# A change to a kernel

A Trainium2 kernel in Tile. Each change is traced through the code before it is run; then its result is given, and at the end why.

## The inputs

From the reference program:

~~~python
D_MODEL = 1024
BATCH = 1
SEQ = 256
DEPTH = 2
MEM_LEN = 256
EPS = 1e-6
D_FF = 2816
CONV_WIDTH = 3
CONV_CH = D_MODEL // 2
SWA_HEADS = 8
SWA_KV_HEADS = 2
SWA_HEAD_DIM = 64
WINDOW = 128
MOBA_HEADS = 8
MOBA_KV_HEADS = 4
MOBA_HEAD_DIM = D_MODEL // MOBA_HEADS
MOBA_BLOCK = 256
MOBA_TOPK = 3
MOBA_Q_CHUNK = 16
REL_BUCKETS = 32
REL_MAX_DIST = 128
REL_HEADS = SWA_HEADS
XA_HEADS = 4
XA_HEAD_DIM = 128
XA_W = XA_HEADS * XA_HEAD_DIM
N_EVEN = (DEPTH + 1) // 2
N_ODD = DEPTH // 2
SWA_Q_W = SWA_HEADS * SWA_HEAD_DIM
SWA_KV_W = SWA_KV_HEADS * SWA_HEAD_DIM
EVEN_IN = 3 * CONV_CH + SWA_Q_W + 2 * SWA_KV_W
EVEN_MIX = CONV_CH + SWA_Q_W
MOBA_Q_W = MOBA_HEADS * MOBA_HEAD_DIM
MOBA_KV_W = MOBA_KV_HEADS * MOBA_HEAD_DIM
ODD_IN = MOBA_Q_W + 2 * MOBA_KV_W
kernel_name = 'hybrid_shortconv_swa_moba_macaron'
_drawn_inputs = setup_inputs
def setup_inputs(seed: int = 0) -> dict:
    key = jax.random.key(seed)
    ks = jax.random.split(key, 32)
    f32 = jnp.float32
    def w(k, shape, fan_in):
        return jax.random.normal(k, shape, f32) * fan_in ** -0.5
    def gain(k, shape):
        return 1.0 + 0.02 * jax.random.normal(k, shape, f32)
    return {
        'x': jax.random.normal(ks[0], (BATCH, SEQ, D_MODEL), f32),
        'mem': jax.random.normal(ks[1], (BATCH, MEM_LEN, D_MODEL), f32),
        'ffn1_norm': gain(ks[2], (DEPTH, D_MODEL)),
        'ffn1_w_gate': w(ks[3], (DEPTH, D_MODEL, D_FF), D_MODEL),
        'ffn1_w_up': w(ks[4], (DEPTH, D_MODEL, D_FF), D_MODEL),
        'ffn1_w_down': w(ks[5], (DEPTH, D_FF, D_MODEL), D_FF),
        'mix_norm': gain(ks[6], (DEPTH, D_MODEL)),
        'ev_w_in': w(ks[7], (N_EVEN, D_MODEL, EVEN_IN), D_MODEL),
        'ev_conv_w': w(ks[8], (N_EVEN, CONV_WIDTH, CONV_CH), CONV_WIDTH),
        'ev_sinks': 0.5 * jax.random.normal(ks[9], (N_EVEN, SWA_HEADS), f32),
        'ev_w_out': w(ks[10], (N_EVEN, EVEN_MIX, D_MODEL), EVEN_MIX),
        'od_w_in': w(ks[11], (N_ODD, D_MODEL, ODD_IN), D_MODEL),
        'od_w_out': w(ks[12], (N_ODD, MOBA_Q_W, D_MODEL), MOBA_Q_W),
        'rel_bias': 0.2 * jax.random.normal(ks[13], (REL_BUCKETS, REL_HEADS), f32),
        'xa_norm': gain(ks[14], (DEPTH, D_MODEL)),
        'xa_w_q': w(ks[15], (DEPTH, D_MODEL, XA_W), D_MODEL),
        'xa_w_kv': w(ks[16], (DEPTH, D_MODEL, 2 * XA_W), D_MODEL),
        'xa_w_o': w(ks[17], (DEPTH, XA_W, D_MODEL), XA_W),
        'mem_norm': gain(ks[18], (D_MODEL,)),
        'ffn2_norm': gain(ks[19], (DEPTH, D_MODEL)),
        'ffn2_w_gate': w(ks[20], (DEPTH, D_MODEL, D_FF), D_MODEL),
        'ffn2_w_up': w(ks[21], (DEPTH, D_MODEL, D_FF), D_MODEL),
        'ffn2_w_down': w(ks[22], (DEPTH, D_FF, D_MODEL), D_FF),
        'final_norm': gain(ks[23], (D_MODEL,)),
    }
def setup_inputs(seed=0):
    import zlib
    import numpy as np
    out = dict(_drawn_inputs(seed))
    spreads = {}
    factors = {'ffn1_norm': 4.157,
     'ev_sinks': 5.402,
     'xa_norm': 8.0,
     'mem_norm': 8.0,
     'ffn2_norm': 6.158,
     'final_norm': 2.901}
    for name, (base, spread) in spreads.items():
        noise = np.random.default_rng([zlib.crc32(name.encode()), seed]).standard_normal(out[name].shape)
        drawn = base * np.exp(spread * noise) if base else spread * noise
        out[name] = __import__('jax').numpy.asarray(drawn.astype(out[name].dtype))
    for name, factor in factors.items():
        out[name] = (out[name] * factor).astype(out[name].dtype)
    return out
~~~

## The kernel

This version passes the check below.

~~~python
import heapq
import math
from collections import deque
from contextlib import ExitStack
from itertools import chain
import numpy as np
import concourse.bacc as bacc
import concourse.bass as bass
import concourse.tile as tile
from concourse import mybir
from concourse.bass_utils import run_bass_kernel_spmd
from concourse.masks import make_identity
F32 = mybir.dt.float32
F32R = mybir.dt.float32r
AF = mybir.ActivationFunctionType
ALU = mybir.AluOpType
AX = mybir.AxisListType
PSUM = bass.MemoryType.PSUM
DRAM = bass.MemoryType.DRAM
P = 128
D = 1024
KT = D // P
S = 256
FF = 2816
FT = FF // P
DEPTH = 2
EPS = 1e-6
NEG = -1e30
BUCKETS = 32
MAX_DIST = 128
WINDOW = 128
XA, EARLY_XA, EARLY_OD = 3, 3, 5
WARM = 9
BLK = 8
CHUNK = 16
NTILES = 4 * (2 * KT * FT + FT * KT) + KT * 18 + KT * KT + KT * 16 + KT * KT + 2 * (KT * 12 + 4 * KT)
NORMS = ["ffn1_norm", "mix_norm", "xa_norm", "ffn2_norm"]
VCOL = {(n, l): (i * DEPTH + l) * KT for i, n in enumerate(NORMS) for l in range(DEPTH)}
VCOL["mem_norm"] = len(NORMS) * DEPTH * KT
VCOL["conv"] = VCOL["mem_norm"] + KT
NVEC = VCOL["conv"] + 3 * 4
class Stream:
    AHEAD_BLOCKS = 4
    AHEAD_CHUNKS = 3
    BUFS = 5
    def __init__(self, nc, pool, src):
        self.nc, self.pool, self.src = nc, pool, src
        self.order = []
        self.raw, self.split = {}, {}
        self.n_loaded = self.n_split = 0
        self.due = deque()
        self.n_due = 0
        self.fine = False
    def load(self, cuts=(0, CHUNK)):
        c = self.n_loaded
        t = self.raw[c] = self.pool.tile([P, CHUNK * P], F32, name="raw", bufs=4)
        self.n_loaded += 1
        for i, j in zip(cuts, cuts[1:]):
            self.nc.sync.dma_start(t[:, i * P:j * P], self.src[c][:, i * P:j * P])
            yield
    def _load_to(self, n):
        while self.n_loaded < min(n, NTILES // CHUNK):
            for _ in self.load():
                pass
    def _due_to(self, n):
        while self.n_due < min(n, NTILES // BLK):
            self.due.append(self.n_due)
            self.n_due += 1
    def fill(self, cuts=None):
        if not self.due:
            return
        cuts = cuts or ((0, BLK // 2, BLK) if self.fine else (0, BLK))
        b = self.due.popleft()
        c, o = divmod(b * BLK, CHUNK)
        self._load_to(c + 1)
        raw = self.raw[c][:, o * P:(o + BLK) * P]
        hi = self.pool.tile([P, BLK * P], F32R, name="whi", bufs=self.BUFS)
        lo = self.pool.tile([P, BLK * P], F32R, name="wlo", bufs=self.BUFS)
        for i, j in zip(cuts, cuts[1:]):
            at = slice(i * P, j * P)
            self.nc.scalar.activation(hi[:, at], raw[:, at], AF.Copy)
            self.nc.vector.tensor_tensor(lo[:, at], raw[:, at], hi[:, at].bitcast(F32), op=ALU.subtract)
        self.split[b] = (hi, lo)
        self.split.pop(b - self.BUFS, None)
        self.n_split = b + 1
    def flush(self):
        while self.due:
            self.fill()
    def take(self, name, layer, row, col, n=1):
        i = len(self.order)
        for k in range(n):
            self.order.append((name, layer, row, col + k * P, 1) if n == 1 else
                              (name, layer, row, col + k % 2 * 2 * P + k // 2, 2))
        b, o = divmod(i, BLK)
        assert o + n <= BLK and n in (1, 4)
        self._load_to(b * BLK // CHUNK + 1 + self.AHEAD_CHUNKS)
        self._due_to(b + 1 + self.AHEAD_BLOCKS)
        while self.n_split <= b:
            self.fill()
        hi, lo = self.split[b]
        return hi[:, o * P:(o + n) * P], lo[:, o * P:(o + n) * P]
class Order:
    def __init__(self):
        self.t = 0.0
        self.tasks = []
        self.n = 0
    def after(self, delay, fn, cost):
        heapq.heappush(self.tasks, (self.t + delay, self.n, fn, cost))
        self.n += 1
    def run(self, fillers):
        fillers = deque(fillers)
        while self.tasks or fillers:
            if self.tasks and self.tasks[0][0] <= self.t:
                self._task()
                continue
            ready = fillers[0][0]() if fillers else math.inf
            if ready <= self.t or (fillers and not self.tasks):
                _, fn, cost = fillers.popleft()
                self.t = max(self.t, ready if ready < math.inf else self.t)
                self.t += cost
                fn()
            elif self.tasks and self.tasks[0][0] <= ready:
                self.t = self.tasks[0][0]
                self._task()
            else:
                self.t = ready
    def _task(self):
        _, _, fn, cost = heapq.heappop(self.tasks)
        self.t += cost
        fn()
def always():
    return 0.0
def paired(t):
    return t.rearrange("p (b a) -> p a b", b=2)
def halves(t):
    return t.rearrange("p (b a) -> p b a", b=2)
def unpaired(ps):
    return ps.rearrange("p (a b) -> p b a", b=2)
class Split:
    def __init__(self, t):
        v = t.rearrange("p (b m a) -> p b m a", b=2, m=2)
        self.v, self.hi, self.lo = v, v[:, :, 0], v[:, :, 1]
        self.both = paired(t)
        self.high, self.low = self.both[:, :P], self.both[:, P:]
def build(nc, tc, ctx, a):
    consts = ctx.enter_context(tc.tile_pool(name="consts", bufs=1))
    wpool = ctx.enter_context(tc.tile_pool(name="wpool", bufs=1))
    act = ctx.enter_context(tc.tile_pool(name="act", bufs=1))
    psum = ctx.enter_context(tc.tile_pool(name="psum", bufs=1, space=PSUM))
    dram = ctx.enter_context(tc.tile_pool(name="dram", bufs=1, space=DRAM))
    def acc_tile():
        return psum.tile([P, 512], F32, name="acc", bufs=4)
    def sc_tile():
        return psum.tile([P, 512], F32, name="sc", bufs=2)
    def tr_tile():
        return psum.tile([P, 512], F32, name="tr", bufs=2)
    def w1():
        return act.tile([P, S], F32, name="w1", bufs=8)
    def w2():
        return act.tile([P, 512], F32, name="w2", bufs=6)
    x = consts.tile([P, KT, S], F32, name="x")
    vecs = consts.tile([P, NVEC], F32, name="vecs")
    ws = Stream(nc, wpool, a["w"])
    nc.scalar.dma_start(vecs, a["vecs"])
    pieces = chain(ws.load((0, 3, 9, CHUNK)), ws.load((0, 8, CHUNK)))
    for k, n in ((0, 1), (1, 1), (2, 2), (4, 2), (6, 2)):
        nc.sync.dma_start(x[:, k:k + n], a["xT"][:, k:k + n])
        next(pieces)
    ws._load_to(ws.AHEAD_CHUNKS)
    ident = consts.tile([P, P], F32, name="ident")
    make_identity(nc, ident)
    ones = consts.tile([P, 1], F32, name="ones")
    nc.gpsimd.memset(ones, 1.0)
    mhalf = consts.tile([P, 2], F32, name="mhalf")
    nc.gpsimd.memset(mhalf, -0.5)
    warm = act.tile([P, 2], F32, name="ms", bufs=2)
    nc.scalar.activation(warm, mhalf, AF.Silu)
    pt = tr_tile()
    for _ in range(WARM):
        nc.tensor.matmul(pt[:, :P], ident, ident, start=True, stop=True)
    pe = Order()
    def col(key, k):
        c = VCOL[key] + k
        return vecs[:, c:c + 1]
    class Normed:
        pass
    def new_normed(key, name, n_bufs, keep=False):
        n = Normed()
        n.key = key
        n.x = [None] * KT
        n.name, n.n_bufs = name, n_bufs
        n.acc = None
        n.ready = False
        n.waiting = []
        n.keep = keep
        return n
    def normed_tile(n, k, src):
        g = col(n.key, k)
        n.x[k] = x2 = Split(act.tile([P, 2 * S], F32R, name=n.name, bufs=n.n_bufs))
        nc.scalar.activation(x2.hi, halves(src), AF.Copy, scale=g)
        nc.vector.scalar_tensor_tensor(x2.lo, halves(src), g, x2.hi.bitcast(F32), op0=ALU.mult, op1=ALU.subtract)
        if not n.ready:
            squares(n, k, src)
    def squares(n, k, src):
        if k == 0:
            n.acc = act.tile([P, S], F32, name="sqacc", bufs=2)
            nc.gpsimd.tensor_tensor(n.acc, src, src, op=ALU.mult)
            return
        sq = act.tile([P, S], F32, name="sq", bufs=2)
        if k < KT - 1:
            nc.gpsimd.tensor_tensor(sq, src, src, op=ALU.mult)
            nc.gpsimd.tensor_tensor(n.acc, n.acc, sq, op=ALU.add)
        else:
            nc.scalar.activation(sq, src, AF.Square)
            nc.vector.tensor_tensor(n.acc, n.acc, sq, op=ALU.add)
    def norm_scale(n, delay=2300):
        def sums():
            pt = tr_tile()
            for t in range(2):
                nc.tensor.matmul(pt[:, t:t + 1], n.acc[:, t * P:(t + 1) * P], ones, start=True, stop=True)
            ms = act.tile([P, 2], F32, name="ms", bufs=2)
            nc.vector.tensor_scalar(ms, pt[:, :2], 1.0 / D, EPS, op0=ALU.mult, op1=ALU.add)
            n.rcol = act.tile([P, 2], F32, name="rcolm" if n.keep else "rcol", bufs=1 if n.keep else 2)
            nc.gpsimd.tensor_tensor(n.rcol, ms, mhalf, op=ALU.pow)
            pe.after(1700, spread, 120)
        def spread():
            pt = tr_tile()
            for t in range(2):
                nc.tensor.transpose(pt[:, t * P:(t + 1) * P], n.rcol[:, t:t + 1].to_broadcast([P, P]), ident)
            n.rbc = act.tile([P, S], F32, name="rbcm" if n.keep else "rbc", bufs=1 if n.keep else 2)
            nc.scalar.activation(n.rbc, pt[:, :S], AF.Copy)
            n.ready = True
            ws.fine = False
            for fn in n.waiting:
                fn()
            n.waiting = []
        pe.after(delay, sums, 250)
    def when_scaled(n, fn):
        if n.ready:
            fn()
        else:
            n.waiting.append(fn)
    def mm(ps, w, x2, start, stop):
        nc.tensor.matmul(ps, w[0], x2.both, start=start, stop=False)
        nc.tensor.matmul(ps[:, :S], w[1], x2.high, start=False, stop=stop)
    def mm_narrow(ps, w, x2, start, stop):
        nc.tensor.matmul(ps[:, :S], w[0], x2.high, start=start, stop=False)
        nc.tensor.matmul(ps[:, :S], w[0], x2.low, start=False, stop=False)
        nc.tensor.matmul(ps[:, :S], w[1], x2.high, start=False, stop=stop)
    def join(out, ps):
        nc.scalar.activation(halves(out), unpaired(ps[:, S:]), AF.Copy)
        nc.vector.tensor_tensor(halves(out), unpaired(ps[:, :S]), halves(out), op=ALU.add)
        return out
    def group(name, layer, c, n, evac):
        cell = []
        def part(ks):
            def go():
                if ks[0] == 0:
                    cell.append(acc_tile())
                ps = cell[0]
                for k in ks:
                    mm_narrow(ps, ws.take(name, layer, k * P, c), n.x[k], k == 0, k == KT - 1)
                if ks[-1] == KT - 1:
                    src = unpaired(ps[:, :S])
                    if not n.ready:
                        src = halves(w1())
                        nc.scalar.activation(src, unpaired(ps[:, :S]), AF.Copy)
                    when_scaled(n, lambda: evac(src))
            return always, go, len(ks) * 327
        return [part(range(4)), part(range(4, 8))]
    def group_tok(name, layer, c, n, evac):
        ps = []
        def part(ks):
            def go():
                if ks[0] == 0:
                    ps.extend(acc_tile() for _ in range(2))
                for k in ks:
                    wh, wl = (paired(w) for w in ws.take(name, layer, k * P, c, 4))
                    for t in range(2):
                        xh, xl = (n.x[k].v[:, t, h] for h in range(2))
                        nc.tensor.matmul(ps[t], xh, wh, start=k == 0, stop=False)
                        nc.tensor.matmul(ps[t], xh, wl, start=False, stop=False)
                        nc.tensor.matmul(ps[t], xl, wh, start=False, stop=k == KT - 1)
                if ks[-1] == KT - 1:
                    when_scaled(n, lambda: evac(ps))
            return always, go, len(ks) * 1300
        return [part(range(k, k + 2)) for k in range(0, KT, 2)]
    def add_to_x(j, part, nxt):
        nc.vector.tensor_tensor(halves(x[:, j]), part, halves(x[:, j]), op=ALU.add)
        normed_tile(nxt, j, x[:, j])
    def split_tile(src):
        x2 = Split(act.tile([P, 2 * S], F32R, name="h", bufs=FT))
        nc.scalar.activation(x2.hi, halves(src), AF.Copy)
        nc.vector.tensor_tensor(x2.lo, halves(src), x2.hi.bitcast(F32), op=ALU.subtract)
        return x2
    def to_tokens(out):
        def go():
            for u in range(2):
                for c in range(2):
                    pt = tr_tile()
                    for k in range(4):
                        nc.tensor.transpose(pt[:, k * P:(k + 1) * P], x[:, 4 * c + k, u * P:(u + 1) * P], ident)
                    nc.scalar.activation(out[:, u, c * 512:(c + 1) * 512], pt, AF.Copy)
        return go
    def ffn(which, layer, n, nxt, first=False, last=False):
        h = [None] * FT
        cur = {}
        def gates():
            for f in range(3):
                cur[f, 0] = acc_tile()
            for k in range(KT):
                for f in range(3):
                    w = ws.take(f"{which}_w_gate", layer, k * P, f * P)
                    mm(cur[f, 0], w, n.x[k], k == 0, k == KT - 1)
            for f in range(3):
                cur[f, 0] = join(w1(), cur[f, 0])
        def gate_up(f, part, ks):
            def go():
                if ks[0] == 0:
                    cur[f, part] = acc_tile()
                ps = cur[f, part]
                w = f"{which}_w_{'up' if part else 'gate'}"
                for k in ks:
                    mm(ps, ws.take(w, layer, k * P, f * P), n.x[k], k == 0, k == KT - 1)
                if ks[-1] == KT - 1:
                    cur[f, part] = join(w1(), ps)
                    if part == 1:
                        when_scaled(n, lambda: evac(f, cur[f, 0], cur[f, 1]))
            return always, go, len(ks) * 327
        def evac(f, g, u):
            nc.vector.tensor_tensor(g, g, n.rbc, op=ALU.mult)
            nc.scalar.activation(g, g, AF.Silu)
            ws.fill()
            nc.vector.tensor_tensor(u, g, u, op=ALU.mult)
            ws.fill()
            h[f] = split_tile(u)
            ws.flush()
        def down(j):
            def go():
                ps = acc_tile()
                ws.fine = j == KT - 1
                for k in range(FT):
                    w = ws.take(f"{which}_w_down", layer, k * P, j * P)
                    (mm_narrow if ws.fine else mm)(ps, w, h[k], k == 0, k == FT - 1)
                t = w1()
                part = unpaired(ps[:, :S]) if ws.fine else halves(join(t, ps))
                nc.vector.scalar_tensor_tensor(halves(t), part, 0.5, halves(n.rbc), op0=ALU.mult, op1=ALU.mult)
                add_to_x(j, halves(t), nxt)
                ws.flush()
            return always, go, FT * 327
        def down_tok():
            late = 2 * (ws.BUFS - 1)
            half_r = act.tile([P, 2], F32, name="half_r", bufs=1)
            pe.after(30000, lambda: nc.vector.tensor_scalar(half_r, n.rcol, 0.5, None, op0=ALU.mult), 0)
            pss, got, mean = {}, {}, [EPS, EPS]
            def part(fs, *regions):
                c = regions[0][1] // 512
                def go():
                    for f in fs:
                        if (f, c) not in got:
                            got[f, c] = ws.take(f"{which}_w_down", layer, f * P, c * 512, 4)
                        for reg in regions:
                            u, c0, c1 = reg
                            if f == 0:
                                pss[reg] = (sc_tile if c == 1 and c1 - c0 == 512 else acc_tile)()[:, :c1 - c0]
                            ps = pss[reg]
                            wh, wl = (paired(w)[:, (c0 - c * 512) // 2:(c1 - c * 512) // 2] for w in got[f, c])
                            hh, hl = (h[f].v[:, u, m] for m in range(2))
                            nc.tensor.matmul(ps, hh, wh, start=f == 0, stop=False)
                            nc.tensor.matmul(ps, hh, wl, start=False, stop=False)
                            nc.tensor.matmul(ps, hl, wh, start=False, stop=f == FT - 1)
                    if fs[-1] == FT - 1:
                        for u, c0, c1 in regions:
                            evac_tok(u, slice(c0, c1), pss[u, c0, c1])
                return always, go, sum(len(fs) * (c1 - c0) * 654 // 512 for _, c0, c1 in regions)
            def evac_tok(u, at, ps):
                y = xtok[:, u, at]
                nc.vector.scalar_tensor_tensor(y, ps, half_r[:, u:u + 1], y, op0=ALU.mult, op1=ALU.add)
                ss = act.tile([P, 1], F32, name="ss", bufs=2)
                nc.scalar.activation(w2()[:, :at.stop - at.start], y, AF.Square, accum_out=ss)
                ms = act.tile([P, 1], F32, name="mean", bufs=4)
                nc.vector.tensor_scalar(ms, ss, 1.0 / D, mean[u], op0=ALU.mult, op1=ALU.add)
                mean[u] = ms
                if at.stop < D:
                    nc.gpsimd.tensor_tensor(y, y, gfin[:, at], op=ALU.mult)
                    return
                r = act.tile([P, 1], F32, name="rcol", bufs=2)
                nc.gpsimd.tensor_tensor(r, ms, mhalf[:, 0:1], op=ALU.pow)
                out = a["out"][u * P:(u + 1) * P]
                nc.scalar.activation(xtok[:, u, :512], xtok[:, u, :512], AF.Copy, scale=r)
                nc.scalar.dma_start(out[:, :512], xtok[:, u, :512])
                nc.vector.scalar_tensor_tensor(y, y, r, gfin[:, at], op0=ALU.mult, op1=ALU.mult)
                if at.start > 512:
                    y = xtok[:, u, 512:at.start]
                    nc.vector.tensor_scalar(y, y, r, None, op0=ALU.mult)
                nc.sync.dma_start(out[:, 512:], xtok[:, u, 512:])
            end = range(FT - late, FT)
            right = ((0, 512, D), (1, 512, 768), (1, 768, D))
            return [part(range(i, i + 2), (0, 0, 512), (1, 0, 512)) for i in range(0, FT, 2)] + [
                part(range(FT - late), *right)] + [part(end, reg) for reg in right]
        norm_scale(n)
        parts = (range(4), range(4, KT))
        ups = [(always, gates, 3 * KT * 327)] if first else []
        ups += [gate_up(f, part, ks) for f in range(FT) for part in range(2) for ks in parts
                if not (first and part == 0 and f < 3)]
        if last:
            xtok = act.tile([P, 2, D], F32, name="bias", bufs=1)
            gfin = act.tile([P, D], F32, name="kT", bufs=2)
            src = a["final_norm"]
            nc.sync.dma_start(gfin, bass.AP(tensor=src.tensor, offset=src.offset, ap=[[0, P], [1, D]]))
            pe.after(20000, to_tokens(xtok), 2000)
        pe.run(ups + (down_tok() if last else [down(j) for j in range(KT)]))
    def softmax(ps, spans, bias, sink):
        pr = w2()
        m = act.tile([P, 2], F32, name="m", bufs=4)
        neg = act.tile([P, 2], F32, name="neg", bufs=4)
        den = act.tile([P, 2], F32, name="den", bufs=4)
        inv = act.tile([P, 2], F32, name="inv", bufs=4)
        if bias is None:
            nc.vector.tensor_reduce(neg, ps.rearrange("p (t k) -> p t k", t=2), axis=AX.X, op=ALU.max, negate=True)
            src = ps
        else:
            for t, (a0, a1) in enumerate(spans):
                nc.vector.tensor_tensor_reduce(pr[:, a0:a1], ps[:, a0:a1], bias[:, 0 if t else P:], 1.0,
                                               NEG if sink is None else sink, ALU.add, ALU.max, m[:, t:t + 1])
            nc.vector.tensor_scalar(neg, m, -1.0, None, op0=ALU.mult)
            src = pr
        for t, (a0, a1) in enumerate(spans):
            nc.scalar.activation(pr[:, a0:a1], src[:, a0:a1], AF.Exp, bias=neg[:, t:t + 1], accum_out=den[:, t:t + 1])
        if sink is not None:
            es = act.tile([P, 2], F32, name="es", bufs=4)
            nc.scalar.activation(es, neg, AF.Exp, bias=sink)
            ws.fill()
            nc.vector.tensor_tensor(den, den, es, op=ALU.add)
        else:
            ws.fill()
        nc.vector.reciprocal(inv, den)
        for t, (a0, a1) in enumerate(spans):
            nc.vector.tensor_scalar(pr[:, a0:a1], pr[:, a0:a1], inv[:, t:t + 1], None, op0=ALU.mult)
        return pr
    CAUSAL = ((0, P), (P, 3 * P))
    FULL = ((0, S), (S, 2 * S))
    def scores(q, k, causal):
        ps = sc_tile()
        if causal:
            nc.tensor.matmul(ps[:, :P], q[:, :P], k[:, :P], start=True, stop=True)
            nc.tensor.matmul(ps[:, P:3 * P], q[:, P:], k, start=True, stop=True)
        else:
            for t in range(2):
                nc.tensor.matmul(ps[:, t * S:(t + 1) * S], q[:, t * P:(t + 1) * P], k, start=True, stop=True)
        return ps
    def turn(pr, causal):
        pt = tr_tile()
        blocks = ((0, 0), (1, 1), (2, 2)) if causal else ((0, 0), (1, 2), (2, 1), (3, 3))
        for to, at in blocks:
            nc.tensor.transpose(pt[:, to * P:(to + 1) * P], pr[:, at * P:(at + 1) * P], ident)
        n = len(blocks) * P
        out = w2()
        nc.scalar.activation(out[:, :n], pt[:, :n], AF.Copy)
        return out
    def weigh(out, v, pT, causal):
        nc.tensor.matmul(out, v(0), pT[:, :S], start=True, stop=False)
        if causal:
            nc.tensor.matmul(out[:, P:], v(1), pT[:, S:3 * P], start=False, stop=True)
        else:
            nc.tensor.matmul(out, v(1), pT[:, S:], start=False, stop=True)
    def attend(heads, done, causal, values=always):
        n = len(heads)
        state = {}
        def go_scores():
            pss = [scores(q, k, causal) for q, k, *_ in heads]
            state["p"] = [softmax(ps if not causal else ps[:, :3 * P], CAUSAL if causal else FULL, b, s)
                          for ps, (_, _, _, b, s, _) in zip(pss, heads)]
            pe.after(2600 + 1500 * n, go_turn, 250 * n)
        def go_turn():
            state["pT"] = [turn(p, causal) for p in state["p"]]
            pe.after(700 + 300 * n, go_weigh, 700 * n)
        def go_weigh():
            if values() == math.inf:
                pe.after(1500, go_weigh, 0)
                return
            out = tr_tile()[:, :S]
            for pT, (_, _, v, _, _, (r0, r1)) in zip(state["pT"], heads):
                weigh(out[r0:r1], v, pT, causal)
            done(split_tile(out))
            ws.flush()
        pe.after(900, go_scores, 660 * n if causal else 900 * n)
    def out_proj(name, layer, o, nxt, early):
        n_k = len(o)
        fillers = []
        for js, cut in ((range(0, 4), early), (range(4, 8), n_k)):
            ps = {}
            for part in (range(0, cut), range(cut, n_k)):
                if not part:
                    continue
                for j in js:
                    def ready(part=part):
                        got = [o[k] for k in part]
                        return math.inf if any(g is None for g in got) else max(g[1] for g in got)
                    def go(j=j, part=part, ps=ps):
                        if part[0] == 0:
                            ps[j] = acc_tile()
                        for k in part:
                            mm_narrow(ps[j], ws.take(name, layer, k * P, j * P), o[k][0], k == 0, k == n_k - 1)
                        if part[-1] == n_k - 1:
                            add_to_x(j, unpaired(ps[j][:, :S]), nxt)
                            ws.flush()
                    fillers.append((ready, go, len(part) * 327))
        return fillers
    line = dram.tile([2, 8, 384], F32, name="line")
    dists = dram.tile([2, P, 8, 384], F32, name="dists")
    def make_bias():
        tab = consts.tile([BUCKETS + 1, 8], F32, name="tab")
        nc.gpsimd.dma_start(tab[:BUCKETS], a["rel_bias"])
        nc.gpsimd.memset(tab[BUCKETS:BUCKETS + 1], NEG)
        sinks = consts.tile([P, 8], F32, name="sinks")
        nc.gpsimd.dma_start(sinks, bass.AP(tensor=a["ev_sinks"].tensor, offset=a["ev_sinks"].offset, ap=[[0, P], [1, 8]]))
        oh = act.tile([BUCKETS + 1, 768], F32, name="bias", bufs=1)
        nc.gpsimd.dma_start(oh, a["onehot"])
        by = act.tile([8, 768], F32, name="kT", bufs=2)
        for h in range(2):
            pt = tr_tile()
            nc.tensor.matmul(pt[:8, :384], tab, oh[:, h * 384:(h + 1) * 384], start=True, stop=True)
            nc.vector.tensor_copy(by[:, h * 384:(h + 1) * 384], pt[:8, :384])
        nc.gpsimd.dma_start(line.rearrange("w h i -> h w i"), by.rearrange("h (w i) -> h w i", w=2))
        for i in range(2):
            nc.gpsimd.dma_start(dists[i], bass.AP(tensor=line.tensor, offset=line.offset + i * 8 * 384,
                                                  ap=[[0, P], [1, 8 * 384]]).rearrange("p (h i) -> p h i", h=8))
        return sinks
    def load_bias(which):
        t = act.tile([P, 8, 256], F32, name="bias", bufs=1)
        nc.gpsimd.dma_start(t, bass.AP(tensor=dists.tensor, offset=dists.offset + which * P * 8 * 384 + 127,
                                       ap=[[8 * 384 - 1, P], [384, 8], [1, 256]]))
        return t
    def k_groups(name, layer, c, n, kT, n_heads):
        def evac(h):
            return lambda t: nc.vector.tensor_tensor(halves(kT[:, h]), t, halves(n.rbc), op=ALU.mult)
        return [f for h in range(n_heads) for f in group(name, layer, c + h * P, n, evac(h))]
    made = set()
    def v_group(name, layer, c, n, v):
        def evac(pss):
            for t, ps in enumerate(pss):
                nc.scalar.activation(v[:, t], ps, AF.Copy, scale=n.rcol[:, t:t + 1])
            made.add(id(v))
        return group_tok(name, layer, c, n, evac)
    def kv_tiles():
        return (act.tile([P, 4, S], F32, name="kT", bufs=2), act.tile([P, 2, 512], F32, name="v", bufs=2))
    def collector(o, i):
        def done(t):
            o[i] = (t, pe.t + 900)
        return done
    def even_mixer(n, nxt, bias, sinks, extra):
        kT = act.tile([P, S], F32, name="kev", bufs=1)
        v = act.tile([P, 2, P], F32, name="vev", bufs=1)
        o = [None] * 8
        def evac_k(t):
            nc.vector.tensor_tensor(halves(kT), t, halves(n.rbc), op=ALU.mult)
        def evac_v(t):
            vT = w1()
            nc.vector.tensor_tensor(halves(vT), t, halves(n.rbc), op=ALU.mult)
            def go():
                pt = tr_tile()
                for i in range(2):
                    nc.tensor.transpose(pt[:, i * P:(i + 1) * P], vT[:, i * P:(i + 1) * P], ident)
                nc.scalar.activation(v.rearrange("p t d -> p (t d)"), pt[:, :S], AF.Copy)
            pe.after(800, go, 150)
        def evac_q(i):
            def fn(t):
                q = act.tile([P, S], F32, name="q", bufs=3)
                nc.vector.scalar_tensor_tensor(halves(q), t, 64 ** -0.5, halves(n.rbc), op0=ALU.mult, op1=ALU.mult)
                heads = []
                for s in range(2):
                    r = (64 * s, 64 * s + 64)
                    h = i + 4 * s
                    heads.append((q[r[0]:r[1]], kT[r[0]:r[1]], lambda t, r=r: v[:, t, r[0]:r[1]], bias[:, h],
                                  sinks[:, h:h + 1], r))
                attend(heads, collector(o, 4 + i), True)
            return fn
        conv = {}
        def evac_c(c):
            def fn(t):
                conv[c] = act.tile([P, S], F32, name="cg", bufs=2)
                nc.vector.tensor_tensor(halves(conv[c]), t, halves(n.rbc), op=ALU.mult)
            return fn
        def evac_u(c):
            def fn(t):
                u = w1()
                nc.vector.tensor_tensor(halves(u), t, halves(n.rbc), op=ALU.mult)
                cv = act.tile([P, S + 2], F32, name="cv", bufs=2)
                nc.gpsimd.memset(cv[:, :2], 0.0)
                nc.gpsimd.tensor_tensor(cv[:, 2:], u, conv[c], op=ALU.mult)
                conv[c] = cv
            return fn
        def evac_b(c):
            def fn(t):
                cv = conv[c]
                taps = [col("conv", j * 4 + c) for j in range(3)]
                b = w1()
                nc.vector.tensor_tensor(halves(b), t, halves(n.rbc), op=ALU.mult)
                y = w1()
                nc.vector.tensor_scalar(y, cv[:, :S], taps[0], None, op0=ALU.mult)
                nc.vector.scalar_tensor_tensor(y, cv[:, 1:S + 1], taps[1], y, op0=ALU.mult, op1=ALU.add)
                nc.vector.scalar_tensor_tensor(y, cv[:, 2:S + 2], taps[2], y, op0=ALU.mult, op1=ALU.add)
                nc.vector.tensor_tensor(y, y, b, op=ALU.mult)
                collector(o, c)(split_tile(y))
                ws.flush()
            return fn
        W = "ev_w_in"
        f = group(W, 0, 2048, n, evac_k) + group(W, 0, 2176, n, evac_v)
        for i in range(4):
            f += group(W, 0, 1536 + i * P, n, evac_q(i))
        for c in range(4):
            f += group(W, 0, 512 + c * P, n, evac_c(c)) + group(W, 0, 1024 + c * P, n, evac_u(c))
            f += group(W, 0, c * P, n, evac_b(c))
        norm_scale(n)
        pe.run(f + extra + out_proj("ev_w_out", 0, o, nxt, 8))
    def odd_mixer(n, nxt, bias, extra):
        kT, v = kv_tiles()
        o = [None] * 8
        def evac_q(h):
            def fn(t):
                q = act.tile([P, S], F32, name="q", bufs=3)
                nc.vector.scalar_tensor_tensor(halves(q), t, 128 ** -0.5, halves(n.rbc), op0=ALU.mult, op1=ALU.mult)
                c = h // 2
                attend([(q, kT[:, c], lambda t: v[:, t, c * P:(c + 1) * P], bias[:, h], None, (0, P))],
                       collector(o, h), True)
            return fn
        W = "od_w_in"
        f = k_groups(W, 0, 1024, n, kT, 4) + v_group(W, 0, 1536, n, v)
        for h in range(8):
            f += group(W, 0, h * P, n, evac_q(h))
        norm_scale(n)
        pe.run(f + extra + out_proj("od_w_out", 0, o, nxt, EARLY_OD))
    def memory(layer, n, nxt, kT, v, extra):
        o = [None] * 4
        def evac_q(h):
            def fn(t):
                q = act.tile([P, S], F32, name="q", bufs=3)
                nc.vector.scalar_tensor_tensor(halves(q), t, 128 ** -0.5, halves(n.rbc), op0=ALU.mult, op1=ALU.mult)
                attend([(q, kT[:, h], lambda t: v[:, t, h * P:(h + 1) * P], None, None, (0, P))],
                       collector(o, h), False, lambda: 0.0 if id(v) in made else math.inf)
            return fn
        norm_scale(n)
        f = [group("xa_w_q", layer, h * P, n, evac_q(h)) for h in range(4)]
        f[XA:XA] = [extra]
        pe.run(list(chain(*f)) + out_proj("xa_w_o", layer, o, nxt, EARLY_XA))
    xn = lambda key: new_normed(key, "x", KT)
    n = xn(("ffn1_norm", 0))
    ws._due_to(ws.AHEAD_BLOCKS)
    for k in range(KT):
        normed_tile(n, k, x[:, k])
        if k % 2 == 0:
            ws.fill(((0, 3, 6, BLK), (0, 1, 4, BLK), (0, BLK), (0, BLK))[k // 2])
    nxt = xn(("mix_norm", 0))
    early = {}
    def biases():
        early["sinks"] = make_bias()
        early["bias"] = load_bias(0)
    mn = new_normed("mem_norm", "h", FT, keep=True)
    def load_mem():
        mem = wpool.tile([P, KT, S], F32, name="raw", bufs=4)
        nc.sync.dma_start(mem, a["memT"])
        return mem
    def mem_scale():
        mem = load_mem()
        for k in range(KT):
            squares(mn, k, mem[:, k])
        norm_scale(mn, 30000)
    pe.after(30000, biases, 0)
    pe.after(60000, mem_scale, 0)
    ffn("ffn1", 0, n, nxt, first=True)
    bias, sinks = early["bias"], early["sinks"]
    kv = {}
    def mem_keys(layer):
        kv[layer] = kv_tiles()
        pe.after(9000, lambda: [normed_tile(mn, k, m[:, k]) for m in [load_mem()] for k in range(KT)], 0)
        return k_groups("xa_w_kv", layer, 0, mn, kv[layer][0], 4)
    def mem_values(layer):
        return v_group("xa_w_kv", layer, 512, mn, kv[layer][1])
    n, nxt = nxt, xn(("xa_norm", 0))
    even_mixer(n, nxt, bias, sinks, mem_keys(0))
    bias = load_bias(1)
    n, nxt = nxt, xn(("ffn2_norm", 0))
    memory(0, n, nxt, *kv[0], mem_values(0))
    n, nxt = nxt, xn(("ffn1_norm", 1))
    ffn("ffn2", 0, n, nxt)
    n, nxt = nxt, xn(("mix_norm", 1))
    ffn("ffn1", 1, n, nxt)
    n, nxt = nxt, xn(("xa_norm", 1))
    odd_mixer(n, nxt, bias, mem_keys(1))
    n, nxt = nxt, xn(("ffn2_norm", 1))
    memory(1, n, nxt, *kv[1], mem_values(1))
    ffn("ffn2", 1, nxt, None, last=True)
    assert len(ws.order) == NTILES, (len(ws.order), NTILES)
    return ws.order
def onehot():
    dist = 255 - np.arange(384)
    n = np.maximum(dist, 0)
    exact = BUCKETS // 2
    nf = np.maximum(n, 1).astype(np.float32)
    large = exact + (np.log(nf / np.float32(exact)) / np.float32(math.log(MAX_DIST / exact))
                     * np.float32(BUCKETS - exact)).astype(np.int32)
    bucket = np.where(n < exact, n, np.minimum(large, BUCKETS - 1))
    rows = np.zeros((BUCKETS + 1, 2, 384), np.float32)
    for w, ok in enumerate(((dist >= 0) & (dist < WINDOW), dist >= 0)):
        row = np.where(ok, bucket, BUCKETS)
        rows[row, w, np.arange(384)] = 1.0
    return rows.reshape(BUCKETS + 1, 768)
def tokens_last(m):
    return np.ascontiguousarray(m.reshape(S, KT, P).transpose(2, 1, 0))
def kernel(**inputs):
    inp = {k: np.asarray(v) for k, v in inputs.items()}
    nc = bacc.Bacc("TRN2", target_bir_lowering=False, num_devices=1)
    shapes = {"w": (NTILES // CHUNK, P, CHUNK * P), "xT": (P, KT, S), "memT": (P, KT, S), "vecs": (P, NVEC), "final_norm": (1, D),
              "rel_bias": (BUCKETS, 8), "ev_sinks": (1, 8), "onehot": (BUCKETS + 1, 768)}
    a = {k: nc.dram_tensor(f"in_{k}", s, F32, kind="ExternalInput").ap() for k, s in shapes.items()}
    a["out"] = nc.dram_tensor("out", (S, D), F32, kind="ExternalOutput").ap()
    with tile.TileContext(nc, schedule_with_timeline_sim=True) as tc, ExitStack() as ctx:
        order = build(nc, tc, ctx, a)
    heads = np.concatenate([np.r_[i * 64:i * 64 + 64, (i + 4) * 64:(i + 4) * 64 + 64] for i in range(4)])
    cols = np.r_[0:1536, 1536 + heads, 2048:2304]
    rows = np.r_[0:512, 512 + heads]
    w = {k: inp[k] for k in inp if "_w_" in k}
    w["ev_w_in"] = inp["ev_w_in"][:, :, cols]
    w["ev_w_out"] = inp["ev_w_out"][:, rows]
    stream = np.empty((NTILES // CHUNK, P, CHUNK, P), inp["x"].dtype)
    for i, (name, layer, r, c, step) in enumerate(order):
        stream[i // CHUNK, :, i % CHUNK] = w[name][layer, r:r + P, c:c + P * step:step]
    vecs = [inp[n][l].reshape(KT, P) for n in NORMS for l in range(DEPTH)]
    vecs += [inp["mem_norm"].reshape(KT, P)]
    vecs += [inp["ev_conv_w"][0].reshape(12, P)]
    arrays = {
        "w": stream.reshape(shapes["w"]),
        "xT": tokens_last(inp["x"][0]),
        "memT": tokens_last(inp["mem"][0]),
        "vecs": np.ascontiguousarray(np.concatenate(vecs).T),
        "final_norm": inp["final_norm"].reshape(1, D),
        "rel_bias": np.ascontiguousarray(inp["rel_bias"]),
        "ev_sinks": np.ascontiguousarray(inp["ev_sinks"]),
        "onehot": onehot(),
    }
    r = run_bass_kernel_spmd(nc, [{f"in_{k}": v for k, v in arrays.items()}], core_ids=[0])
    return r.results[0]["out"].reshape(1, S, D)
~~~

## The check

Each version is built for the chip and then run in the instruction-level simulator with its race detector on. The run must end, and the outputs must be finite and agree with the reference within bounds. A version can fail by a data race, a semaphore race, a deadlock, NaN or inf, wrong values, a read of memory that it has not written, or a refusal by the build. The simulator fills memory that was never written with NaN and refuses most reads of bytes that still belong to an earlier tile. Tile gives a tile its slot at its first write; tiles of one tag take their slots in the order in which the code first writes them, while other ready work may be reordered; a deadlock over slots is found when the kernel is built. The race detector takes semaphore waits and drains, with what follows from them, as order. Queue order serves between TensorE's matmuls and transposes, except in the row-tile case below; on another engine it does not order a compute instruction's write after an earlier compute instruction's read, whatever the distance. It also counts as data races, when nothing orders them, two engines on one PSUM bank and 32-partition quadrant, reads included; two matmuls from different row tiles of one tiling mode into one bank and quadrant; and two Pool instructions in which different Q7 cores both read or both write the same 16 partitions, the cores being counted from each operand's start partition. A wait on an engine's compute instruction covers its earlier compute instructions. Most reads of SBUF or PSUM bytes last written under another tensor's name are refused, padding included.

## Change 1, to the kernel above

~~~diff
--- before.py
+++ after.py
@@ -158,6 +158,8 @@
         return act.tile([P, S], F32, name="w1", bufs=8)
     def w2():
         return act.tile([P, 512], F32, name="w2", bufs=6)
+    def p2():
+        return act.tile([P, 512], F32R, name="p2", bufs=4)
     x = consts.tile([P, KT, S], F32, name="x")
     vecs = consts.tile([P, NVEC], F32, name="vecs")
     ws = Stream(nc, wpool, a["w"])
@@ -421,7 +423,7 @@
             src = ps
         else:
             for t, (a0, a1) in enumerate(spans):
-                nc.vector.tensor_tensor_reduce(pr[:, a0:a1], ps[:, a0:a1], bias[:, 0 if t else P:], 1.0,
+                nc.vector.tensor_tensor_reduce(pr[:, a0:a1], ps[t], bias[:, 0 if t else P:], 1.0,
                                                NEG if sink is None else sink, ALU.add, ALU.max, m[:, t:t + 1])
             nc.vector.tensor_scalar(neg, m, -1.0, None, op0=ALU.mult)
             src = pr
@@ -469,7 +471,7 @@
         state = {}
         def go_scores():
             pss = [scores(q, k, causal) for q, k, *_ in heads]
-            state["p"] = [softmax(ps if not causal else ps[:, :3 * P], CAUSAL if causal else FULL, b, s)
+            state["p"] = [softmax([ps[:, a0:a1] for a0, a1 in CAUSAL] if causal else ps, CAUSAL if causal else FULL, b, s)
                           for ps, (_, _, _, b, s, _) in zip(pss, heads)]
             pe.after(2600 + 1500 * n, go_turn, 250 * n)
         def go_turn():
@@ -485,6 +487,55 @@
             done(split_tile(out))
             ws.flush()
         pe.after(900, go_scores, 660 * n if causal else 900 * n)
+    def attend_two(q, k2, v2, biases, sinks, done):
+        state = {}
+        def go_scores():
+            q2 = Split(p2())
+            nc.scalar.activation(q2.hi, halves(q), AF.Copy)
+            nc.vector.tensor_tensor(q2.lo, halves(q), q2.hi.bitcast(F32), op=ALU.subtract)
+            both = [sc_tile(), sc_tile()]
+            for t in range(2):
+                ps = both[t][:, :(t + 1) * S]
+                kh, kl = (paired(k)[:, :(t + 1) * P] for k in k2)
+                qh, ql = (q2.v[:, t, m] for m in range(2))
+                nc.tensor.matmul(ps, qh, kh, start=True, stop=False)
+                nc.tensor.matmul(ps, qh, kl, start=False, stop=False)
+                nc.tensor.matmul(ps, ql, kh, start=False, stop=True)
+            state["p"] = [softmax([ps[:, :(t + 1) * S].rearrange("p (k s) -> p s k", s=2)[:, s] for t, ps in enumerate(both)],
+                                  CAUSAL, biases[s], sinks[s]) for s in range(2)]
+            pe.after(5600, go_turn, 700)
+        def go_turn():
+            first, last = tr_tile(), tr_tile()
+            for s, pr in enumerate(state["p"]):
+                for to, at in ((0, 0), (1, 1)):
+                    nc.tensor.transpose(first[:, s * S + to * P:s * S + (to + 1) * P], pr[:, at * P:(at + 1) * P], ident)
+            for s, pr in enumerate(state["p"]):
+                nc.tensor.transpose(last[:, s * P:(s + 1) * P], pr[:, 2 * P:3 * P], ident)
+            hi, lo, end = p2(), p2(), p2()
+            nc.scalar.activation(hi, first, AF.Copy)
+            nc.vector.tensor_tensor(lo, first, hi.bitcast(F32), op=ALU.subtract)
+            end = Split(end)
+            nc.scalar.activation(end.hi, halves(last[:, :S]), AF.Copy)
+            nc.vector.tensor_tensor(end.lo, halves(last[:, :S]), end.hi.bitcast(F32), op=ALU.subtract)
+            state["pT"] = (paired(hi), paired(lo)), (end.high, end.low)
+            pe.after(1600, go_weigh, 1000)
+        def go_weigh():
+            out = tr_tile()
+            for t, (ph, pl) in enumerate(state["pT"]):
+                ps = out if t == 0 else out[:, S:]
+                vh, vl = v2(t)
+                nc.tensor.matmul(ps, vh, ph, start=t == 0, stop=False)
+                nc.tensor.matmul(ps, vh, pl, start=False, stop=False)
+                nc.tensor.matmul(ps, vl, ph, start=False, stop=t == 1)
+            x2 = Split(act.tile([P, 2 * S], F32R, name="h", bufs=FT))
+            for s in range(2):
+                r = slice(64 * s, 64 * s + 64)
+                src = halves(out.rearrange("p (q s) -> p s q", s=2)[r, s])
+                nc.scalar.activation(x2.hi[r], src, AF.Copy)
+                nc.vector.tensor_tensor(x2.lo[r], src, x2.hi[r].bitcast(F32), op=ALU.subtract)
+            done(x2)
+            ws.flush()
+        pe.after(1400, go_scores, 1000)
     def out_proj(name, layer, o, nxt, early):
         n_k = len(o)
         fillers = []
@@ -549,12 +600,23 @@
         def done(t):
             o[i] = (t, pe.t + 900)
         return done
-    def even_mixer(n, nxt, bias, sinks, extra):
-        kT = act.tile([P, S], F32, name="kev", bufs=1)
-        v = act.tile([P, 2, P], F32, name="vev", bufs=1)
+    def kv2_tiles():
+        k = act.tile([P, 4 * S], F32R, name="kT", bufs=2)
+        for s in range(4):
+            r = slice(64 * (1 - s % 2), 64 * (1 - s % 2) + 64)
+            nc.gpsimd.memset(k[r, s * S:(s + 1) * S].bitcast(F32), 0.0)
+        v = act.tile([P, 2 * S], F32R, name="v", bufs=2)
+        return (k[:, :2 * S], k[:, 2 * S:]), (v[:, :S], v[:, S:])
+    def even_mixer(n, nxt, bias, sinks, kv2, extra):
+        k2, v2 = kv2
         o = [None] * 8
         def evac_k(t):
+            kT = w1()
             nc.vector.tensor_tensor(halves(kT), t, halves(n.rbc), op=ALU.mult)
+            for s in range(2):
+                r, at = slice(64 * s, 64 * s + 64), slice(s * S, (s + 1) * S)
+                nc.scalar.activation(k2[0][r, at], kT[r], AF.Copy)
+                nc.vector.tensor_tensor(k2[1][r, at], kT[r], k2[0][r, at].bitcast(F32), op=ALU.subtract)
         def evac_v(t):
             vT = w1()
             nc.vector.tensor_tensor(halves(vT), t, halves(n.rbc), op=ALU.mult)
@@ -562,19 +624,15 @@
                 pt = tr_tile()
                 for i in range(2):
                     nc.tensor.transpose(pt[:, i * P:(i + 1) * P], vT[:, i * P:(i + 1) * P], ident)
-                nc.scalar.activation(v.rearrange("p t d -> p (t d)"), pt[:, :S], AF.Copy)
+                nc.scalar.activation(v2[0], pt[:, :S], AF.Copy)
+                nc.vector.tensor_tensor(v2[1], pt[:, :S], v2[0].bitcast(F32), op=ALU.subtract)
             pe.after(800, go, 150)
         def evac_q(i):
             def fn(t):
-                q = act.tile([P, S], F32, name="q", bufs=3)
+                q = act.tile([P, S], F32, name="q", bufs=2)
                 nc.vector.scalar_tensor_tensor(halves(q), t, 64 ** -0.5, halves(n.rbc), op0=ALU.mult, op1=ALU.mult)
-                heads = []
-                for s in range(2):
-                    r = (64 * s, 64 * s + 64)
-                    h = i + 4 * s
-                    heads.append((q[r[0]:r[1]], kT[r[0]:r[1]], lambda t, r=r: v[:, t, r[0]:r[1]], bias[:, h],
-                                  sinks[:, h:h + 1], r))
-                attend(heads, collector(o, 4 + i), True)
+                attend_two(q, k2, lambda t: [v[:, t * P:(t + 1) * P] for v in v2], [bias[:, i], bias[:, i + 4]],
+                           [sinks[:, h:h + 1] for h in (i, i + 4)], collector(o, 4 + i))
             return fn
         conv = {}
         def evac_c(c):
@@ -619,7 +677,7 @@
         o = [None] * 8
         def evac_q(h):
             def fn(t):
-                q = act.tile([P, S], F32, name="q", bufs=3)
+                q = act.tile([P, S], F32, name="q", bufs=2)
                 nc.vector.scalar_tensor_tensor(halves(q), t, 128 ** -0.5, halves(n.rbc), op0=ALU.mult, op1=ALU.mult)
                 c = h // 2
                 attend([(q, kT[:, c], lambda t: v[:, t, c * P:(c + 1) * P], bias[:, h], None, (0, P))],
@@ -635,7 +693,7 @@
         o = [None] * 4
         def evac_q(h):
             def fn(t):
-                q = act.tile([P, S], F32, name="q", bufs=3)
+                q = act.tile([P, S], F32, name="q", bufs=2)
                 nc.vector.scalar_tensor_tensor(halves(q), t, 128 ** -0.5, halves(n.rbc), op0=ALU.mult, op1=ALU.mult)
                 attend([(q, kT[:, h], lambda t: v[:, t, h * P:(h + 1) * P], None, None, (0, P))],
                        collector(o, h), False, lambda: 0.0 if id(v) in made else math.inf)
@@ -678,7 +736,7 @@
     def mem_values(layer):
         return v_group("xa_w_kv", layer, 512, mn, kv[layer][1])
     n, nxt = nxt, xn(("xa_norm", 0))
-    even_mixer(n, nxt, bias, sinks, mem_keys(0))
+    even_mixer(n, nxt, bias, sinks, kv2_tiles(), mem_keys(0))
     bias = load_bias(1)
     n, nxt = nxt, xn(("ffn2_norm", 0))
     memory(0, n, nxt, *kv[0], mem_values(0))
~~~

### Trace

1. Hunks in order.
 - `p2()`: new SBUF tag, F32R [128,512], 2048 B, `bufs=4`.
 - `softmax` and `attend`: causal scores become a list, read as `ps[t]`.
 - `attend_two`: uses tags `sc` (2), `tr` (2), `p2` (4), `h`, and `w2` through softmax.
 - `kv2_tiles`: puts even keys and values in tags `kT` and `v`, with four Pool memsets; `kev` and `vev` go.
 - `evac_k`, `evac_v`, `evac_q`: write hi/lo splits.
 - `q` goes from 3 to 2 slots in three places.
 - The `even_mixer` call passes `kv2_tiles()`.

2. Does SBUF still fit? Bytes per partition, small tiles taken as 32:
 - consts: x 8192, vecs 352, ident 512, four small 128 = 9184.
 - wpool: 32768 + 20480 + 20480 = 73728.
 - act, unchanged tags: w1 8192, w2 12288, sq and sqacc 4096, rbc and rbcm 3072, h 45056, x 16384, bias 8192, kT 8192, v 8192, cg 2048, cv 2112, 32 small slots 1024 = 118848.
 - act, changed: q 2048, p2 8192.
 
 The total is 212000. The Trainium skill's SBUF page leaves about 208 KiB. It fits by about 800 B, and three `q` slots would not.

3. Do `kT` and `v` rotate safely? `kT` is first written as `by`, then `k`, then layer-0 memory keys, layer-1 keys and `gfin`. `k` takes the second slot; the memory keys take `by`'s, whose DMA reader is done. The layer-1 keys come long after the even mixer. `v` rotates likewise.

4. Is every byte of `k` written? s=0 zeroes rows 64–127 of columns 0–255, s=1 rows 0–63 of 256–511, and s=2,3 the same in the low half. `evac_k` writes rows 0–63 of 0–255 and rows 64–127 of 256–511 in both halves. All bytes are covered, and a contraction over 128 rows gives one head per column block.

5. Are score shapes right? `paired(k)[:, :(t+1)*P]` is [128,128,2] for t=0 and [128,256,2] for t=1, so N is 256 and 512, within one bank. Column order is key then head; `rearrange("p (k s) -> p s k", s=2)[:, s]` undoes it, giving 128 and 256 keys against spans (0,128) and (128,384). The list for `ps[t]` matches.

6. Are `go_weigh` shapes right? `paired(hi)` is [128,256,2], because `hi` holds head s, query q at s*256+q. Output columns are q*2+s, and `out[:, S:]` is queries 128–255, which is what `end` covers. The t=0 opening matmul writes the whole bank. Rows r of head s are then taken out, so the values agree.

7. Slots of `p2` and `tr` depend on the order in which `Order.run` emits the tasks. Can a `go_turn` be emitted before the previous pair's `go_weigh`? Times relative to the start of `even_mixer`, each group part costing 4*327 = 1308:
 - k: 1308, 2616. `sums` (due 2300) ends 2866; `spread` is due 4566.
 - v: 4174, 5482. `spread` ends 5602; the values `go` is due 6402.
 - q0: 6910; `go` ends 7060; q0 ends 8368, scores0 due 9768.
 - q1: 9676 (the zero-cost memory task due 9000 runs), 10984, scores1 due 12384. scores0 ends 11984, turn0 due 17584.
 - q2: 13292. scores1 ends 14292, turn1 due 19892. q2 ends 15600, scores2 due 17000.
 - q3: 16908, 18216, scores3 due 19616.
 - At 18216: scores2 ends 19216; turn0 (17584) ends 19916, so weigh0 is due 21516.
 - Next in the heap is scores3 (19616), ending 20916. Then turn1 (19892 ≤ 20916) ends 21616.
 - Only then comes weigh0 (21516).
 
 The emitted order is scores0, scores1, scores2, turn0, scores3, turn1, weigh0.

8. First writes of `p2` in that order: q2_0, q2_1, q2_2, hi0, lo0, end0, q2_3, hi1, lo1, end1. With four slots:
 - q2_0 to q2_2 and hi0 fill them.
 - lo0 and end0 take the slots of q2_0 and q2_1, freed by their score matmuls.
 - q2_3 takes q2_2's slot; hi1 takes q2_3's after scores3.
 - lo1 finds hi0, lo0, end0 and hi1 live.
 
 `state["pT"]` hands hi0, lo0 and end0 to weigh0, so none is released until weigh0's matmuls run. hi1 waits for weigh1.

9. Can weigh0 be moved ahead, since ready work may be reordered? It begins with `out = tr_tile()`. First writes of `tr` in code order: first0, last0, first1, last1, out0. With `bufs=2`, first1 and last1 take both slots, and out0 needs one back. `first1` is released only after both `hi` and `lo` of turn1 have read it: `nc.vector.tensor_tensor(lo, first, ...)` is lo1, which has no slot. `last1` is released after `end.hi` and `end.lo` of turn1, and end1 comes after lo1 in `p2` and has no slot either. Tiles of one tag keep code order, so out0 cannot pass first1 or last1.

10. Could another release break the cycle? lo1 needs hi0, lo0 or end0 back, which needs weigh0; weigh0 needs a `tr` slot; the `tr` slots need lo1 or end1. No other reader or writer of these tiles exists. No data-dependent timing enters, because `Order` works on fixed costs. The cycle closes.

11. Remaining places: `x2.hi[r]` evacuations start at partitions 0 and 64 and agree with their PSUM source rows. The memsets through `bitcast(F32)` touch disjoint bytes; whether the builder objects to F32 zeros read as F32R, the Trainium skill does not say. Reducing `q` to 2 only delays a later query's evacuation until an earlier split or score read ends.

12. Weighing: layout and space appear sound, the space narrowly. The slot cycle between `p2` and `tr` follows from fixed emission times on every schedule and should be met while the kernel is built, before any simulated access. The forecast is a deadlock over slots at turn1.

Verdict before the run: it deadlocks (chance of passing: 7 in 100).

### Result

The version deadlocked.

~~~text
DeadlockException: Deadlock detected!
Tile tr_2514 (needed by I-2515, InstMatmult from kernel.py::527) is waiting for a slot of tag 'tr' (without tag= or offset=, a tile's tag is its name) of pool 'psum' (bufs=2); all of that tag's slots are held by tr_2499, tr_2500.
Tile p2_2508 (needed by I-2511, InstTensorTensor from kernel.py::516) is waiting for a slot of tag 'p2' (without tag= or offset=, a tile's tag is its name) of pool 'act' (bufs=4); all of that tag's slots are held by p2_2449, p2_2450, p2_2451, p2_2507.
Tile raw_3366 (needed by I-3367, InstDMACopy from kernel.py::59) is waiting for a slot of tag 'raw' (without tag= or offset=, a tile's tag is its name) of pool 'wpool' (bufs=4); all of that tag's slots are held by raw_3075, raw_3129, raw_3218, raw_3292.
Tile whi_3213 (needed by I-3215, InstActivation from kernel.py::81) is waiting for a slot of tag 'whi' (without tag= or offset=, a tile's tag is its name) of pool 'wpool' (bufs=5); all of that tag's slots are held by whi_3131, whi_3165, whi_3169, whi_3173, whi_3177.
If the tiles on a line above must be live at the same time, raise bufs= for their tag or give some of them another tag.
  line 776, in kernel: with tile.TileContext(nc, schedule_with_timeline_sim=True) as tc, ExitStack() as ctx:
~~~

## Trying a fix

Steps 8 to 10 found it. `tr_2514` is weigh0's `out`, blocked by turn1's `tr_2499` and `tr_2500`; `p2_2508` is lo1, blocked by `p2_2449` to `p2_2451` (hi0, lo0, end0) and `p2_2507` (hi1). Weigh0 must be emitted before turn1.

~~~diff
--- before.py
+++ after.py
@@ -488,4 +488,5 @@
             ws.flush()
         pe.after(900, go_scores, 660 * n if causal else 900 * n)
+    weighing = []
     def attend_two(q, k2, v2, biases, sinks, done):
         state = {}
@@ -506,4 +507,8 @@
             pe.after(5600, go_turn, 700)
         def go_turn():
+            if weighing:
+                pe.after(500, go_turn, 0)
+                return
+            weighing.append(state)
             first, last = tr_tile(), tr_tile()
             for s, pr in enumerate(state["p"]):
@@ -534,4 +539,5 @@
                 nc.scalar.activation(x2.hi[r], src, AF.Copy)
                 nc.vector.tensor_tensor(x2.lo[r], src, x2.hi[r].bitcast(F32), op=ALU.subtract)
+            weighing.pop()
             done(x2)
             ws.flush()
@@ -603,7 +609,5 @@
     def kv2_tiles():
         k = act.tile([P, 4 * S], F32R, name="kT", bufs=2)
-        for s in range(4):
-            r = slice(64 * (1 - s % 2), 64 * (1 - s % 2) + 64)
-            nc.gpsimd.memset(k[r, s * S:(s + 1) * S].bitcast(F32), 0.0)
+        nc.gpsimd.memset(k.bitcast(F32), 0.0)
         v = act.tile([P, 2 * S], F32R, name="v", bufs=2)
         return (k[:, :2 * S], k[:, 2 * S:]), (v[:, :S], v[:, S:])
~~~

At most one pair's hi, lo and end plus one query split are live, so four `p2` slots suffice without more SBUF. Turn0 still precedes scores3, so six `w2` slots hold. The memset now covers all partitions: starting at 64, it put Q7 cores on partitions that other Pool work gives to different cores, which counts as a race when nothing orders the two. The F32 zeros read as F32R and the about 800 spare bytes remain risks; passing is likelier than not. Chance of passing: 77 in 100.

The patched version passed the check.

The run confirms that the cycle is gone; the patched version was not run on a chip. The `weighing` gate cures the fault, giving up emitting a turn while a weigh is pending. "Weigh0 must be emitted before turn1" is too strong: giving `out` a tag outside the cycle would also break it. "At most one pair's `hi`, `lo` and `end` plus one query split are live" holds only once turn0 has its tiles: scores0 to scores2 are emitted before turn0, so three query splits can be live at once. Each is released by its own score matmuls, which wait for no weigh, so four slots still suffice. The full-partition memset cures no race shown here; it orders `evac_k`'s writes after zeros on the same bytes.

## Why change 1 failed

The check's text decides it: tiles of one tag are first written in the order in which the code writes them, so the weigh's `out` cannot pass the later turn's `first` and `last`. Before the change, `turn` copied its single `tr` tile into one `w2` tile, and its own transposes released the `w2` slot of its `pr`, so no turn held a `tr` slot while waiting for a tile that only an earlier weigh could release.

On a chip. The build stops while the instructions are being ordered, so no program exists and nothing reaches a chip.

On a chip. The build stops while the instructions are being ordered, so no program exists and nothing reaches a chip.

The trace in hindsight. The forecast was right, by the real cause. Step 7 decided it, with steps 8 to 10 closing the cycle. Recounted: the 212000 bytes of step 2, the times up to turn1 ending at 21616 with weigh0 due at 21516, and the slot sequence of step 8 all hold.

The patched version keeps the about 800 spare bytes, `q` at two slots and F32 zeros read as F32R, so those doubts of steps 2 and 11 are settled for this check. Its memset has another shape, so its pass does not judge the four memsets of the change. Step 11 looked only at their bytes, while the check's rule on Q7 cores goes by partitions.

To carry over. When a multi-stage task holds tiles of one small tag across stages and takes another small tag in each stage, run the task queue's clock by hand and list the first writes per tag. If a second instance's early stage can be emitted before the first's last stage, look for a cycle: the early stage waits for a slot that only the last stage releases, while the last stage waits for a slot that the early stage holds. Enough slots in one of the tags, another tag, or a different emission order breaks it.
